# A change to a kernel

A Trainium2 kernel in raw Bass. Each change is traced through the code before it is run; then its result is given, and at the end why.

## The inputs

From the reference program:

~~~python
D_MODEL = 1024
BATCH = 1
SEQ = 256
DEPTH = 1
CHUNK = 64
D_CONV = D_MODEL
CONV_WIDTH = 31
SSM_EXPAND = 2
D_INNER = SSM_EXPAND * D_MODEL
HEAD_DIM = 64
N_SSM_HEADS = D_INNER // HEAD_DIM
D_STATE = 128
N_GROUPS = 4
SSM_CONV_WIDTH = 4
D_XBC = D_INNER + 2 * N_GROUPS * D_STATE
D_FF = ((8 * D_MODEL // 3 + 255) // 256) * 256
IN_COLS = 2 * D_CONV + D_INNER + D_XBC + N_SSM_HEADS + 2 * D_MODEL
NORM_EPS = 1e-6
LN_EPS = 1e-5
DEPTH_2 = 2
N_MIXERS = 2
A_HEADS = 8
A_DK = 128
A_DV = 128
A_CONV = 5
A_W = A_HEADS * A_DK
A_VW = A_HEADS * A_DV
A_CONV_CH = 2 * A_W + A_VW
A_IN = 2 * A_W + 2 * A_VW + 4 * A_HEADS
B_HEADS = 4
B_DK = 128
B_DV = 256
B_RANK = 16
B_TAU = 16.0
B_KW = B_HEADS * B_DK
B_VW = B_HEADS * B_DV
B_IN = 2 * B_KW + 2 * B_VW + 2 * B_RANK
D_FF_2 = 4 * D_MODEL
DEEPNORM_ALPHA = (2 * DEPTH_2) ** 0.25
DEEPNORM_BETA = (8 * DEPTH_2) ** -0.25
RMS_EPS = 1e-6
N_A_LAYERS = (DEPTH_2 + 1) // 2
N_B_LAYERS = DEPTH_2 // 2
F32 = jnp.float32
def setup_inputs(seed=0):
    out = dict(first_inputs(seed))
    for name, value in second_inputs(seed + 1).items():
        if name != "x":
            out[name + "_2"] = value
    return out
def setup_inputs(seed=0):
    import zlib
    import numpy as np
    out = dict(_drawn_inputs(seed))
    spreads = {}
    factors = {'b_ada_mix': 5.066,
     'conv_dw_b': 8.0,
     'conv_ln_w': 3.951,
     'conv_ln_b': 8.0,
     'ssm_conv_b': 8.0,
     'd_skip': 8.0,
     'ssm_norm_w': 2.867,
     'b_ada_ffn': 4.08,
     'a_norm_g_2': 8.0,
     'b_gate_b_2': 5.967,
     'b_norm_g_2': 8.0}
    for name, (base, spread) in spreads.items():
        noise = np.random.default_rng([zlib.crc32(name.encode()), seed]).standard_normal(out[name].shape)
        drawn = base * np.exp(spread * noise) if base else spread * noise
        out[name] = __import__('jax').numpy.asarray(drawn.astype(out[name].dtype))
    for name, factor in factors.items():
        out[name] = (out[name] * factor).astype(out[name].dtype)
    return out
~~~

## The kernel

This version passes the check below. Parts that the changes do not touch are left out, as marked.

~~~python
import math
from contextlib import ExitStack
import concourse.bass as bass
from concourse import mybir
F32 = mybir.dt.float32
F32R = mybir.dt.float32r
I32 = mybir.dt.int32
ALU = mybir.AluOpType
ACT = mybir.ActivationFunctionType
P = 128
T = 256
NT = T // P
D = 1024
DT = D // P
KT = 8
COLS = 256
D_INNER = 2048
NH = 32
# ... lines 19 to 33 left out
class Chain:
    def __init__(self, eng, sem):
        self.eng, self.sem, self.n, self.off = eng, sem, 0, 0
    def link(self, ins):
        self.tick(ins)
        self.wait()
    def tick(self, ins):
        ins.then_inc(self.sem, 1)
        self.n += 1
    def wait(self, back=0):
        self.eng.wait_ge(self.sem, self.n - back + self.off)
    def loop(self, j, per, times):
        self.start, self.per, self.times = self.n, per, times
        self.off = j * per
    def done(self):
        assert self.n - self.start == self.per, (self.n - self.start, self.per)
        self.n, self.off = self.start + self.per * self.times, 0
class Section:
    def __init__(self, name, src, nb, kts=(KT,), lo="vector"):
        self.name, self.src, self.nb, self.kts = name, src, nb, list(kts)
# ... lines 54 to 56 left out
def program(nc, a, out):
# ... lines 58 to 99 left out
    ADA_PLAN = {"ssm_out": (0, 1, 1, 1, 1, 0, 0, 0),
                "ffn_in": (0, 1, 0, 1, 0, 1, 0, 1) + (0,) * 14}
    ADA_FIRST = [("w_ada_mix", b) for b in range(8)]
# ... lines 103 to 109 stand in the diff
        s.pos, s.ada = [], []
        s.g0, s.w0, s.t0, s.o0 = len(order), w, t, o
        s.ahead = before is not None and before.lo == s.lo
        if before:
            before.next = s
        for b in range(s.nb):
            s.pos.append(len(order))
# ... lines 117 to 123 stand in the diff
    before.next = None
    SEC["a_out"].ahead, SEC["a_z"].next = True, None
    for s in SECS:
# ... lines 127 to 133 stand in the diff
    for a_, b_ in zip(SECS, SECS[1:]):
        assert b_.flat or not any(a_.ada[-4:])
    def place(s, b, u):
# ... lines 137 to 155 left out
    with ExitStack() as ctx:
# ... lines 157 to 162 left out
        def sem(name):
            return ctx.enter_context(nc.semaphore(name))
        raw = at("raw", 0, [P, 4, KT, COLS])
# ... lines 166 to 168 left out
        H = at("H", 72, [P, DT, T])
        HH = at("HH", 80, [P, DT, T], F32R)
        HL = at("HL", 88, [P, DT, T], F32R)
# ... lines 172 to 176 left out
        ones = maskf[:, P:2 * P]
# ... lines 178 to 188 left out
        dtt = small("dtt", 2 * NH)
        dat = small("dat", 2 * NH)
        spt = [small(f"spt{i}", 64) for i in range(4)]
# ... lines 192 to 195 left out
        UP = ar("UP", 0, [P, DT, T + CW - 1])
# ... lines 197 to 199 left out
        XBC = ar("XBC", 22, [P, 24, T])
# ... lines 201 to 211 left out
        ADAG = ar("ADAG", 54, [P, D])
# ... lines 213 to 216 left out
        ADR = [ar(f"ADR{i}", (46, 54, 38)[i], [P, 2 * D]) for i in range(ADA_RING)]
        XIN = ar("XIN", 22, [P, NT, D])
        ADA = ar("ADA", 30, [P, 2 * D])
# ... lines 220 to 226 left out
        pm = psum("pm", [P, 4, 512])
        landed = [sem(f"landed{i}") for i in range(4)]
        raw_used = sem("raw_used")
        ada_used = sem("ada_used")
# ... lines 231 to 237 stand in the diff
        ws2 = ar("ws2", 92, [P, DT, NH])
        ws3 = ar("ws3", 93, [P, DT, NH])
        masks = sem("masks")
        par_t, par_ok = sem("par_t"), sem("par_ok")
        silu_c, c_in, c_p = sem("silu_c"), sem("c_in"), sem("c_p")
        ada_part, ada_sum, mod_ok = sem("ada_part"), sem("ada_sum"), sem("mod_ok")
# ... lines 244 to 250 stand in the diff
        block = running.enter_context(nc.Block())
        rows, prow = [], {}
        def param(name, ap, n):
            prow[name] = sum(r[1] for r in rows)
            rows.append((ap, n))
# ... lines 256 to 289 left out
        def ada_src(name, b):
            w = a[name][0].rearrange("(k p) c -> p k c", p=P)
            if b < 8:
                return w[:, b, 0:2 * D]
            return w[:, 2 * (b - 8):2 * (b - 8) + 2, 2 * D:3 * D]
        @block.sync
        def _(sp):
            def slot_free(gb, w):
                if not isinstance(gb, int):
                    sp.wait_ge(raw_used, 2 * (w - 3))
                elif gb >= 4:
                    kind, n = order[gb - 4]
                    if kind == "w":
                        sp.wait_ge(raw_used, 2 * (n + 1))
                    else:
# ... lines 305 to 328 stand in the diff
                slot = place(s, b, u) % 4
                slot_free(s.pos[b] if s.flat else b + s.g0, b + s.w0)
                k = kt_of(s, u)
                if s.name == "ffn_in":
                    src = s.src(2 * j + u // 2, u % 2)
                elif s.chunks == 1:
                    src = s.src(b)
                else:
                    pair = 2 * j + u // 2 if s.chunks == 2 else j
                    k0 = sum(s.kts[:u % s.chunks])
                    src = s.src.rearrange("(k p) c -> p k c", p=P)[:, k0:k0 + k, ds(pair * COLS, COLS)]
                sp.dma_start(raw[:, slot, 0:k, :], src).then_inc(landed[slot], 16)
                for n in s.ada[b] if s.flat else ():
                    if n >= ADA_SIDE:
                        load_ada(n)
            def with_sides(s, b, u, j):
# ... lines 345 to 350 left out
                if w in SIDES:
                    w_, src, off, done = SIDES[w]
                    sp.dma_start(w_[:], src.rearrange("(k p) c -> p k c", p=P)[:, :, off:off + NH]).then_inc(done, 16)
            SIDES = {3: (ws1, w_in, OFF_DT, dt_in), 6: (ws2, a_in, A_BA, x_in), 8: (ws3, b_in, B_GL, x_in)}
            for n, s in enumerate(SECS):
                over_blocks(sp, s, lambda b, u, last, j, s=s: with_sides(s, b, u, j))
            sp.wait_ge(out_sem, 16 * 2)
        def landed_wait(eng, s, b, u):
            gb = place(s, b, u)
            eng.wait_ge(landed[gb % 4], 16 * (gb // 4 + 1) + (0 if s.flat else 4 * (b - u)))
        def split_hi(act, s, b, u, h):
# ... lines 362 to 366 left out
            act.activation(whi[:, (s.t0 + 2 * u + h) % 4, 0:k], raw[:, place(s, b, u) % 4, 0:k, h * P:h * P + P],
                           ACT.Copy).then_inc(hi_ready, 1)
        def split_lo(v, s, b, u, h):
# ... lines 370 to 375 left out
            v.tensor_tensor(wlo[:, slot, 0:k], raw[:, place(s, b, u) % 4, 0:k, h * P:h * P + P],
                            whi[:, slot, 0:k].bitcast(F32), ALU.subtract).then_inc(raw_used, 1)
# ... lines 378 to 496 left out
        NORM = {}
        for n, (name, mean, src) in enumerate(norm_list):
            NORM[name] = (n, mean, sum(m for _, m, _ in norm_list[:n]), src)
        HN = {"mix": 0, "ffn": 1, "final": 2, "gdn": 3, "ln1_0": 4, "ln2_0": 5, "gla": 6, "ln1_1": 7, "ln2_1": 8}
# ... lines 501 to 513 left out
        def norm_pe(pe, name):
            n, mean, nm, src = NORM[name]
# ... lines 516 to 528 left out
        def norm_act(act, name, shift, dst=None, between=None):
            n, mean, nm, src = NORM[name]
            sq = SQ[name]
            act.preload_act_table_set("natural_log_exp_and_others")
            for k in range(DT):
# ... lines 534 to 537 left out
                act.activation(sq[:, k], src[:, k], ACT.Square).then_inc(n_sq, 1)
# ... lines 539 to 542 left out
            for k in range(DT):
                act.wait_ge(n_t, 8 * n + k + 1)
                if name == "conv":
                    act.activation(H[:, k], sq[:, k], ACT.Silu, bias=shift(k)).then_inc(u_s, 1)
                    act.wait_ge(u_s, k + 1)
                    act.activation(UH[:, k], H[:, k], ACT.Copy).then_inc(u_hi, 1)
                else:
                    d_ = (HH if dst is None else dst)[:, k]
                    if shift is None:
                        act.activation(d_, sq[:, k], ACT.Copy).then_inc(n_hh, 1)
                    else:
                        act.activation(d_, sq[:, k], ACT.Identity, bias=shift(k)).then_inc(n_hh, 1)
        def inv_sqrt(act, dst, x, size, eps, done):
            act.activation(dst, x, ACT.Ln, bias=sc[:, eps:eps + 1], scale=1.0 / size).then_inc(ln_ok, 1)
            ln_count[0] += 1
            act.wait_ge(ln_ok, ln_count[0])
            act.activation(dst, dst, ACT.Exp, scale=-0.5).then_inc(done, 1)
        ln_count = [0]
        def norm_dve(v, name, scale, shift, between=None):
            n, mean, nm, src = NORM[name]
# ... lines 563 to 569 left out
            for k in range(DT):
                v.scalar_tensor_tensor(sq[:, k], src[:, k], scale(k), NR[:, 1], ALU.mult, ALU.mult).then_inc(n_t, 1)
# ... lines 572 to 575 left out
            for k in range(DT):
                if name == "conv":
                    v.wait_ge(u_hi, k + 1)
                    v.tensor_tensor(UL[:, k], H[:, k], UH[:, k].bitcast(F32), ALU.subtract).then_inc(u_lo, 1)
                    continue
                v.wait_ge(n_hh, 8 * HN[name] + k + 1)
                if shift is None:
                    v.tensor_tensor(HL[:, k], sq[:, k], HH[:, k].bitcast(F32), ALU.subtract).then_inc(n_hl, 1)
                else:
                    v.scalar_tensor_tensor(HL[:, k], sq[:, k], shift(k), HH[:, k].bitcast(F32), ALU.add, ALU.subtract)\
                     .then_inc(n_hl, 1)
        def norm_pool(pool, name, shift, dst):
            n = NORM[name][0]
            for k in range(DT):
                pool.wait_ge(n_t, 8 * n + k + 1)
                pool.tensor_scalar(dst[:, k], SQ[name][:, k], shift(k) if shift else 0.0, None, ALU.add)\
                    .then_inc(full_ok, 1)
# ... lines 593 to 629 left out
        VT2 = ar("VT2", 8, [P, NT, D])
# ... lines 631 to 638 left out
        W67 = ar("W67", 64, [P, 2, 2, 2 * P], F32R)
        SS = [ar(f"SS{u}", 68 + 2 * u, [P, NT, T]) for u in range(2)]
        W05 = ar("W05", 84, [P, 3, 2, 2 * P], F32R)
# ... lines 642 to 648 stand in the diff
        xbc_ok = sem("xbc_ok")
        xs_t, xs_ok, cb_p, cb_ok = sem("xs_t"), sem("xs_ok"), sem("cb_p"), sem("cb_ok")
        seg_p, e_ok, m_ok, y_p, y_ok = (sem(k) for k in ("seg_p", "e_ok", "m_ok", "y_p", "y_ok"))
# ... lines 652 to 655 left out
        ysq, ysum, ystd, yn, yhi, ylo = (sem(k) for k in ("ysq", "ysum", "ystd", "yn", "yhi", "ylo"))
        mg_ok = sem("mg_ok")
        hid_lo = sem("hid_lo")
# ... lines 659 to 668 stand in the diff
            "p_p", "ps_ok", "v_p", "vw_p", "xy_ok", "xz_ok", "m2_ok"))
        s1_p, vna_ok, vn1, r_p, rh_ok, s2_p, vn2, go_p, go_h, go_sq, hn_p, hr_ok, hn_t = (sem(k) for k in (
            "s1_p", "vna_ok", "vn1", "r_p", "rh_ok", "s2_p", "vn2", "go_p", "go_h", "go_sq", "hn_p", "hr_ok", "hn_t"))
# ... lines 672 to 677 left out
        cs = small("cs", 8)
        cum = small("cum", 2 * NH)
# ... lines 680 to 697 left out
        def ffn_in_pe(pe):
# ... lines 699 to 712 left out
            pe_section(pe, s, hrhs, free=free, after=rest_sums3, ready=(lambda k: pe.wait_ge(n_hh, 8 * HN["ffn"] + k + 1),
                                                                lambda k: pe.wait_ge(n_hl, 8 * HN["ffn"] + k + 1)))
        @block.gpsimd
        def _(pool):
# ... lines 717 to 720 left out
            pool.nop().then_inc(masks, 1)
# ... lines 722 to 734 left out
            pool.nop().then_inc(masks, 1)
            def lo_section(s):
                split_section(pool, split_lo, s, None)
# ... lines 738 to 743 stand in the diff
            pool.wait_ge(ylo, 16)
            for lv in range(7):
                b = 1 << lv
# ... lines 747 to 756 left out
                c.link(pool.tensor_tensor(gm[:, lv], lm[:, 0], lm[:, 1], ALU.add))
            c.link(pool.memset(on128[:], 1.0 / P))
            pool.nop().then_inc(mask2, 1)
# ... lines 760 to 777 left out
            pool.nop().then_inc(gz, 1)
# ... lines 779 to 781 left out
            def sums_to(dst, lv, d):
                b = 1 << lv
                n_ = P // (2 * b)
                c.link(pool.memset(dst.bitcast(F32), 1.0))
                left, right = (dst.rearrange("p (n t b) -> p n t b", t=2, b=b)[:, :, side] for side in range(2))
# ... lines 787 to 797 left out
                    c.link(pool.tensor_copy(W67[:, tk, d, P:], sides[d]))
            pool.nop().then_inc(w_ok, 1)
            norm_pool(pool, "ln2_0", par_col("ln2_b"), X)
# ... lines 801 to 807 stand in the diff
                if n == 4:
                    act.wait_ge(c_p, 1)
                    act.activation(cs[:], pm[:, 2, 0:DT], ACT.Silu).then_inc(silu_c, 1)
                    act.preload_act_table_set("natural_log_exp_and_others")
                act.dma_start(PRW[p0:p0 + m, i, :], ap).then_inc(par_in, 16)
            for q in range(4):
                act.wait_ge(xt_p, q + 1)
                act.activation(X[:, 2 * q:2 * q + 2], acc[:, q].rearrange("p (d t) -> p d t", d=2), ACT.Copy)\
                   .then_inc(x_ok, 1)
            def conv_b_hi():
                for h in range(2):
# ... lines 819 to 827 stand in the diff
                   .then_inc(acc_free, 1)
            split_section(act, split_hi, SEC["conv_b"], conv_b)
            def a_more(b):
                if b == 0:
                    act.preload_act_table_set("natural_log_exp_and_others")
                    act.wait_ge(dt_in, 16 * 6)
                    act.activation(dtb[:, NH:], dtb[:, NH:], ACT.Exp).then_inc(ez, 1)
                    act.activation(gab[:, 16:32], gab[:, 16:32], ACT.Exp).then_inc(ez, 1)
                elif b == 1:
                    act.wait_ge(sp_x, 1)
                    act.activation(spt[2][:], spt[1][:], ACT.Exp, scale=-1.0).then_inc(sp_e, 1)
            split_section(act, split_hi, SEC["conv_a"], None, extra=a_more)
            def conv_first(s, dst, w, bias):
                def evac(b, u, h, j):
                    tile_done(act, s, b, h)
                    act.activation(dst[:, ds(2 * b + h, 1)], acc[:, out_slot(s, u, h), 0:T], ACT.Identity,
# ... lines 844 to 846 left out
            def xbc_more(b):
                if b == 0:
                    act.wait_ge(dat_ok, 1)
                    act.activation(dtt[:], dtt[:], ACT.Ln).then_inc(lnd_ok, 1)
# ... lines 851 to 861 left out
            def xs_copy(g_, tk):
                act.wait_ge(xs_t, 2 * g_ + tk + 1)
                if g_ == 0 and tk == 0:
                    act.wait_ge(dt_p, 1)
                if g_ > 1:
                    act.wait_ge(y_p, 8 * (g_ - 1))
                act.activation(XT[:, g_ % 2, tk], pm[:, 3], ACT.Copy).then_inc(xs_ok, 1)
            def z_more(b):
# ... lines 870 to 879 left out
                if b in (3, 4):
                    for gi in (2 * b - 6, 2 * b - 5):
                        act.wait_ge(cb_p, gi + 1)
                        act.activation(CB[:, gi], pm[:, 2 + gi % 2, 0:3 * P], ACT.Copy).then_inc(cb_ok, 1)
# ... lines 884 to 893 left out
            def gate_raw(q):
                s = SEC["g"]
                tile_done(act, s, q // 2, q % 2)
                act.activation(G[:, q], acc[:, out_slot(s, q // 2 % 4, q % 2), 0:T], ACT.Copy).then_inc(acc_free, 1)
# ... lines 898 to 904 left out
            for q in range(16):
# ... lines 906 to 923 left out
                if q == 14:
                    for k in range(DT):
                        act.wait_ge(n_t, 8 * NORM["conv"][0] + k + 1)
                        act.activation(CT[:, k], CT[:, k], ACT.Silu, bias=pc("conv_ln_b", k)).then_inc(u_s, 1)
                        if k:
                            act.wait_ge(u_s, k)
                            act.activation(UH[:, k - 1], CT[:, k - 1], ACT.Copy).then_inc(u_hi, 1)
                    act.wait_ge(u_s, DT)
                    act.activation(UH[:, DT - 1], CT[:, DT - 1], ACT.Copy).then_inc(u_hi, 1)
            def conv_more(b):
# ... lines 934 to 940 left out
                elif b == 2:
                    act.wait_ge(w_used, SEC["conv_out"].t0 + 4)
                    for k in range(16):
                        if k % 4 == 0:
                            act.wait_ge(yn, k // 4 + 1)
                        act.activation(YH[:, k], XBC[:, k], ACT.Copy, scale=pc("ssm_norm_w", k)).then_inc(yhi, 1)
                    act.activation(G[:, 8:16], G[:, 8:16], ACT.Sigmoid).then_inc(sgate_ok, 1)
            split_section(act, split_hi, SEC["conv_out"], None, extra=conv_more)
            def merged_hi(b):
                if b % 2 and b > 1:
                    for i in (b - 3, b - 2):
                        act.wait_ge(mg_ok, i + 1)
                        act.activation(UH[:, i], H[:, i], ACT.Copy).then_inc(u_hi, 1)
# ... lines 954 to 1050 left out
            for g in range(2):
# ... lines 1052 to 1060 left out
                for lv in range(1, 7):
# ... lines 1062 to 1067 left out
                    for u in range(2):
                        act.wait_ge(p_p, 14 * g + 2 * lv + u + 1)
                        act.activation(PS[u][:], bank(u, 0), ACT.Copy).then_inc(ps_ok, 1)
# ... lines 1071 to 1107 left out
            for d in range(2):
                act.dma_start(gw[16 * d:16 * d + 16, d, :], a["b_gate_w2_2"][0, d]).then_inc(gw_in, 16)
                act.dma_start(gw[NH:NH + 1, d, :], a["b_gate_b_2"][0, d:d + 1]).then_inc(gw_in, 16)
# ... lines 1111 to 1125 left out
            def gate_hi(q):
                act.wait_ge(la_ok, q + 1)
                act.activation(LAH[:, q], LA[:, q], ACT.Copy).then_inc(lh_ok, 1)
            def qk_more(b):
                if b == 1:
                    act.wait_ge(gl_p, 1)
                    act.activation(glt[0:NH], pm[0:NH, 3, 0:T], ACT.Copy).then_inc(gl_ok, 1)
# ... lines 1133 to 1145 left out
            def head_copy(h):
                act.wait_ge(bo_p, h + 1)
                o_ = pm[:, 2].rearrange("p (e t) -> p e t", e=2)
                act.activation(H[:, 2 * h:2 * h + 2], o_, ACT.Copy).then_inc(hc_ok, 1)
                act.activation(SQX[:, 2 * h:2 * h + 2], o_, ACT.Square).then_inc(bo_ok, 1)
            def head_std(i):
                act.wait_ge(l2_sum, 2 * i + 2)
                inv_sqrt(act, RS[:, 2 * i:2 * i + 2], pm[:, 3].rearrange("p (e t) -> p e t", e=2), T, 0, l2_std)
            def heads_hi(i):
                act.wait_ge(hr2_ok, i + 1)
                act.activation(HH[:, 4 * i:4 * i + 4], H[:, 4 * i:4 * i + 4], ACT.Copy).then_inc(n_hh, 4)
# ... lines 1157 to 1178 left out
            for q in range(4):
                act.wait_ge(ot_p, q + 1)
                act.activation(XOUT[:, q // 2, ds((q % 2) * 512, 512)], pm[:, q], ACT.Copy).then_inc(ot_ok, 1)
# ... lines 1182 to 1185 left out
        def _(v):
            c = Chain(v, vchain)
# ... lines 1188 to 1191 left out
            def ada_step(dst, src, k, first, free):
                if first:
                    ins = v.tensor_scalar(dst, src, cs[:, k:k + 1], None, ALU.mult)
                else:
                    ins = v.scalar_tensor_tensor(dst, src, cs[:, k:k + 1], dst, ALU.mult, ALU.add)
                if free:
                    ins.then_inc(ada_used, 1)
# ... lines 1199 to 1232 stand in the diff
                    r = raw[:, gb % 4].rearrange("p k c -> p (k c)")
                if b < 8:
                    ada_step(ADA2A[:], r, b, b == 0, True)
                else:
                    dst = ADA2B[:] if name == "w_ada_mix" else ADAG[:]
                    ada_step(dst, r[:, 0:D], 2 * (b - 8), b == 8, False)
                    ada_step(dst, r[:, D:], 2 * (b - 8) + 1, False, True)
            def b_more(b):
                for n in SEC["conv_b"].ada[b]:
# ... lines 1242 to 1247 left out
            def softplus(n, x, dst):
                ax, e, s_, = spt[1][:, 0:x.shape[1]], spt[2][:, 0:x.shape[1]], spt[3][:, 0:x.shape[1]]
                if n:
                    c.link(v.scalar_tensor_tensor(ax, x, -1.0, x, ALU.mult, ALU.max))
                    v.nop().then_inc(sp_x, 1)
                v.wait_ge(sp_e, n + 1)
                c.link(v.tensor_scalar(ax, e, 2.0, None, ALU.add))
                c.link(v.reciprocal(ax, ax))
                c.link(v.tensor_tensor(e, e, ax, ALU.mult))
                c.link(v.tensor_tensor(s_, e, e, ALU.mult))
                c.link(v.tensor_scalar(ax, s_, 1.0 / 17, None, ALU.mult))
                for k in range(7, 0, -1):
                    c.link(v.scalar_tensor_tensor(ax, ax, 1.0 / (2 * k + 1), s_, ALU.add, ALU.mult))
                c.link(v.scalar_tensor_tensor(ax, ax, 1.0, e, ALU.add, ALU.mult))
                c.link(v.tensor_scalar(ax, ax, 2.0, None, ALU.mult))
                c.link(v.scalar_tensor_tensor(dst, x, 0.0, ax, ALU.max, ALU.add))
            def steps():
                v.wait_ge(dt_p, 1)
                v.wait_ge(dt_in, 16 * 6)
                for tk in range(NT):
                    c.link(v.tensor_tensor(spt[0][:, tk * NH:tk * NH + NH], pm[:, 2, tk * NH:tk * NH + NH],
                                           dtb[:, 0:NH], ALU.add))
                c.link(v.scalar_tensor_tensor(spt[1][:], spt[0][:], -1.0, spt[0][:], ALU.mult, ALU.max))
                v.nop().then_inc(sp_x, 1)
            def log_decays():
                v.wait_ge(ez, 1)
                for tk in range(NT):
                    c.link(v.scalar_tensor_tensor(dat[:, tk * NH:tk * NH + NH], dtt[:, tk * NH:tk * NH + NH], -1.0,
                                                  dtb[:, NH:], ALU.mult, ALU.mult))
                c.link(v.tensor_copy(DATH[:], dat[:]))
                c.link(v.tensor_tensor(DATL[:], dat[:], DATH[:].bitcast(F32), ALU.subtract))
                c.link(v.tensor_scalar(dtt[:], dtt[:], 1e-37, None, ALU.max))
                c.link(v.tensor_copy(dsk[0:64, NH:], dsk[0:64, 0:NH:2]))
                c.link(v.tensor_copy(dsk[64:P, NH:], dsk[64:P, 1:NH:2]))
                v.nop().then_inc(dat_ok, 1)
# ... lines 1283 to 1291 stand in the diff
            v.wait_ge(acc_free, 8 + 4)
            split_section(v, split_lo, SEC["conv_a"], conv_a, extra=a_more)
            v.wait_ge(ada_used, 8 + 8)
            v.nop().then_inc(rest_part, 1)
            TAPS = [(i, w_) for tiles in ((0, 1, 2, 3), (4, 5), (6, 7)) for w_ in range(CW) for i in tiles]
            tapped, sums, late = {}, {}, []
            def taps(n):
                for _ in range(min(n, len(TAPS))):
                    i, w_ = TAPS.pop(0)
                    src, at_ = UP[:, i, w_:w_ + T], slice(i % 2 * T, i % 2 * T + T)
# ... lines 1302 to 1331 left out
            def xbc_more(b):
                taps(2)
                if b == 3:
                    v.wait_ge(cum_p, 1)
                    v.wait_ge(lnd_ok, 1)
                    v.tensor_tensor(cum[:], dtt[:], pm[:, 2, 0:2 * NH], ALU.subtract).then_inc(bias_ok, 1)
# ... lines 1338 to 1341 left out
                    v.nop().then_inc(mod_ok, 1)
# ... lines 1343 to 1349 left out
            v.nop().then_inc(pm_free, 1)
# ... lines 1351 to 1357 left out
            def y_out(q):
                v.wait_ge(y_p, 2 * q + 2)
                yt, half = XBC[:, q], y_bank(q)
                v.scalar_tensor_tensor(half, yt, dsk[:, NH + q:NH + q + 1], half, ALU.mult, ALU.add).then_inc(y_ok, 1)
                v.wait_ge(y_ok, q + 1)
                v.tensor_tensor(yt, half, Z[:, q], ALU.mult).then_inc(yz_ok, 1)
            v.wait_ge(cb_ok, 4)
            for q in range(16):
# ... lines 1366 to 1368 left out
                if TAPS:
                    taps(8)
                    if not TAPS:
                        c.wait()
                        v.nop().then_inc(conv_ok, 1)
# ... lines 1374 to 1383 left out
                elif q == 15:
# ... lines 1385 to 1387 left out
                    for k in range(DT):
                        v.wait_ge(u_hi, k + 1)
                        v.tensor_tensor(UL[:, k], CT[:, k], UH[:, k].bitcast(F32), ALU.subtract).then_inc(u_lo, 1)
# ... lines 1391 to 1399 left out
            def y_low(k):
                v.wait_ge(yhi, k + 1)
                v.scalar_tensor_tensor(YL[:, k], XBC[:, k], pc("ssm_norm_w", k), YH[:, k].bitcast(F32), ALU.mult,
                                       ALU.subtract).then_inc(ylo, 1)
# ... lines 1404 to 1416 left out
            def ssm_out(b, u, h, j):
# ... lines 1418 to 1425 left out
                v.tensor_tensor(H[:, i], H[:, i], gt, ALU.add).then_inc(mg_ok, 1)
            def merged_lo(i):
                v.wait_ge(u_hi, 8 + i + 1)
                v.tensor_tensor(UL[:, i], H[:, i], UH[:, i].bitcast(F32), ALU.subtract).then_inc(u_lo, 1)
            def ssm_more(b):
                for n in SEC["ssm_out"].ada[b]:
                    ada_rest(n - 8)
                if b == 4:
                    v.wait_ge(ada_used, 8 + 12)
                    v.nop().then_inc(rest_part, 1)
                elif b == 6:
                    v.wait_ge(rest_sum, 2)
                    c.link(v.tensor_tensor(MOD[:, 16:24], pm[:, 3, 0:8], pc("b_ada_mix", 16, 8), ALU.add))
                    v.nop().then_inc(mod1_ok, 1)
# ... lines 1440 to 1446 left out
            def residual(s, scale):
                def evac(b, u, h, j):
# ... lines 1449 to 1451 left out
                    if scale is None:
                        v.scalar_tensor_tensor(xt_, xt_, ALPHA, ot, ALU.mult, ALU.add).then_inc(acc_free, 1)
# ... lines 1454 to 1477 left out
            def ffn_more(b):
                for n in SEC["ffn_in"].ada[b]:
                    ada_rest(n - 8)
                if b == 8:
                    v.wait_ge(ada_used, 8 + 16)
                    v.nop().then_inc(rest_part, 1)
                elif b == 14:
                    v.wait_ge(rest_sum, 3)
                    c.link(v.tensor_tensor(MOD[:, 40:48], pm[:, 3, 0:8], pc("b_ada_ffn", 16, 8), ALU.add))
                    v.nop().then_inc(mod3_ok, 1)
            split_section(v, split_lo, SEC["ffn_in"], ffn_up, extra=ffn_more)
            v.nop().then_inc(hid_ok, 1)
# ... lines 1490 to 1492 left out
            def gates():
# ... lines 1494 to 1502 left out
                v.nop().then_inc(ab_in, 1)
            def gcol(t_, d, tk, h):
                return t_[:, tk, h + 8 * d:h + 8 * d + 1]
            def decay_sides(h):
# ... lines 1507 to 1509 left out
                ins.then_inc(gl_l, 1)
                v.tensor_scalar(GM[:, 2 * h], maskb[:, P:2 * P], gcol(gd, 1, 0, h), None, ALU.mult)
                v.tensor_scalar(GM[:, 2 * h + 1], maskf[:, 0:P], gcol(gd, 0, 1, h), None, ALU.mult).then_inc(gm_l, 1)
# ... lines 1513 to 1520 left out
            for q in range(4):
                v.wait_ge(ee_a, q + 1)
# ... lines 1523 to 1526 left out
            v.wait_ge(ab_ok, 1)
# ... lines 1528 to 1530 left out
            for i in range(2):
                q8 = QKV[:, 8 * i:8 * i + 8]
                v.wait_ge(qk_std, i + 1)
                flat = "p k t -> p (k t)"
                c.link(v.scalar_tensor_tensor(q8.rearrange(flat), q8.rearrange(flat), P ** -0.5 if i == 0 else 1.0,
                                              (KSQ if i else SQX)[:].rearrange(flat), ALU.mult, ALU.mult))
# ... lines 1537 to 1543 stand in the diff
            def beta_side(l, u):
                for hh, h in enumerate(heads(l)):
                    for tk in range(NT):
                        s_ = 2 * hh + tk
                        c.tick(v.tensor_scalar(ATT[u][:, s_], EF[:, 2 * h + tk], gcol(bet, 0, tk, h), None, ALU.mult))
                c.wait()
                for hh, h in enumerate(heads(l)):
                    for tk in range(NT):
                        s_ = 2 * hh + tk
                        c.tick(v.scalar_tensor_tensor(ATT[u][:, s_], EG[:, 2 * h + tk], gcol(bet, 1, tk, h), ATT[u][:, s_],
                                                      ALU.mult, ALU.add))
# ... lines 1555 to 1569 left out
            def head_lo(l):
                v.wait_ge(n_hh, 8 * HN["gdn"] + 2 * l + 2)
                v.tensor_tensor(HL[:, 2 * l:2 * l + 2], H[:, 2 * l:2 * l + 2], HH[:, 2 * l:2 * l + 2].bitcast(F32),
                                ALU.subtract).then_inc(n_hl, 2)
            for u in range(2):
                beta_side(u, u)
            for g in range(2):
# ... lines 1577 to 1589 left out
                for u in range(2):
# ... lines 1591 to 1595 left out
                    v.tensor_tensor(pairs_b1(XY[u]), id_b1, by_pair(bank(u, 0)), ALU.subtract).then_inc(xy_ok, 1)
                for lv in range(1, 7):
                    b = 1 << lv
                    for u in range(2):
                        if lv < 6:
                            v.wait_ge(v_p, 10 * g + 2 * (lv - 1) + u + 1)
                            d_ = alternate(XY[u], b)
                            v.tensor_tensor(d_, d_, natural(bank(u, 1), b), ALU.subtract).then_inc(xy_ok, 1)
                        v.wait_ge(vw_p, 12 * g + 2 * (lv - 1) + u + 1)
                        d_ = alternate(XYT[u], b)
                        v.tensor_tensor(d_, d_, natural(bank(u, 2), b), ALU.subtract).then_inc(xz_ok, 1)
# ... lines 1607 to 1647 left out
            v.wait_ge(full_ok, 8 * FULL["final"] + 8)
            split_section(v, split_lo, SEC["a_out"], residual(SEC["a_out"], None))
            norm_dve(v, "ln1_0", par_col("ln1_g"), par_col("ln1_b"))
            def mlp(k):
# ... lines 1652 to 1663 left out
                v.wait_ge(full_ok, 8 * FULL[f"ln1_{k}"] + 8)
# ... lines 1665 to 1667 left out
            def gate_log(q):
                v.wait_ge(lt_e, 3 * q + 3)
                v.scalar_tensor_tensor(LA[:, q], pm[:, q], 0.0, LT[:, q], ALU.min, ALU.subtract).then_inc(la_ok, 1)
            def gate_lo(q):
                v.wait_ge(lh_ok, q + 1)
                v.tensor_tensor(LAL[:, q], LA[:, q], LAH[:, q].bitcast(F32), ALU.subtract).then_inc(ll_ok, 1)
# ... lines 1674 to 1685 left out
            def decayed(g, i):
# ... lines 1687 to 1692 left out
                def with_side(d, step):
                    s_ = e_[:, d]
# ... lines 1695 to 1700 left out
            def take(g, i):
                h, lv = g // 4, g % 4 * 2 + i
                s_ = 9 * h + lv + 1
# ... lines 1704 to 1707 left out
                if lv == 0:
                    v.wait_ge(sc_p, s_)
# ... lines 1710 to 1713 left out
                v.wait_ge(sc_p, s_ + 1)
                if lv < 7:
                    v.wait_ge(s_ok, s_)
                    m = gm[:, lv]
                    mask = bass.AP(tensor=m.tensor, offset=m.offset, ap=[m.ap[0], [0, 2], [1, P]])
                    v.copy_predicated(half_of(ss[:, 0, 0:P]), mask.bitcast(I32), found(s_)).then_inc(s_ok, 1)
                else:
                    cross = ss[:, 0, P:T]
                    cross = bass.AP(tensor=cross.tensor, offset=cross.offset, ap=[cross.ap[0], [P, 2], [1, P]])
                    v.tensor_copy(cross, found(s_)).then_inc(s_ok, 1)
# ... lines 1724 to 1727 left out
            def normed(i):
                c.wait()
                v.wait_ge(l2_std, i + 1)
# ... lines 1731 to 1734 left out
            def heads_lo(i):
                v.wait_ge(n_hh, 8 * HN["gla"] + 4 * i + 4)
                v.wait_ge(hr2_ok, i + 1)
                v.tensor_tensor(HL[:, 4 * i:4 * i + 4], H[:, 4 * i:4 * i + 4], HH[:, 4 * i:4 * i + 4].bitcast(F32),
                                ALU.subtract).then_inc(n_hl, 4)
# ... lines 1740 to 1756 left out
            v.wait_ge(full_ok, 8 * FULL["ln2_0"] + 8)
# ... lines 1758 to 1761 left out
        def _(pe):
# ... lines 1763 to 1776 left out
            for bk in range(2):
                for i in range(4 * bk, min(4 * bk + 4, NPT)):
                    n = min(P, NPAR - P * i)
# ... lines 1780 to 1792 stand in the diff
            pe_section(pe, SEC["conv_b"], hrhs, ready=h_parts("mix"))
            def small_tok(w_, src, done):
                for tk in range(NT):
                    for k in range(DT):
                        m = pe.matmul(pm[:, 2, tk * NH:tk * NH + NH], src[:, k, tk * P:tk * P + P], w_[:, k],
                                      start=k == 0, stop=k == DT - 1)
                m.then_inc(done, 1)
            pe.wait_ge(full_ok, 8 * FULL["mix"] + 8)
            pe.wait_ge(dt_in, 16 * 6)
            small_tok(ws1, H, dt_p)
            pe_section(pe, SEC["conv_a"], hrhs)
            def xbc_more(b):
                if b == 2:
                    pe.wait_ge(dat_ok, 1)
                    pe.matmul(pm[:, 2, 0:2 * NH], maskf[:, 0:P], dat[:], start=True, stop=True).then_inc(cum_p, 1)
# ... lines 1808 to 1871 left out
            for q in range(16):
# ... lines 1873 to 1877 left out
                elif q == 10:
                    pe.wait_ge(xs_ok, 8)
                    pe.wait_ge(conv_ok, 1)
# ... lines 1881 to 1926 left out
            for q in range(4):
                for i in range(4):
                    s_ = 4 * q + i
# ... lines 1930 to 2185 left out
~~~

## The check

Each version is built for the chip and then run in the instruction-level simulator with its race detector on. The run must end, and the outputs must be finite and agree with the reference within bounds. A version can fail by a data race, a semaphore race, a deadlock, NaN or inf, wrong values, a read of memory that it has not written, or a refusal by the build. The simulator fills memory that was never written with NaN and refuses most reads of bytes that still belong to an earlier tile.

## Change 1, to the kernel above

~~~diff
--- before.py
+++ after.py
@@ -103,7 +103,7 @@
     ADA_REST = [("w_ada_ffn", b) for b in range(8)] + [("w_ada_mix", b) for b in range(8, 12)] + \
         [("w_ada_ffn", b) for b in range(8, 12)]
     ADA_SIDE, ADA_RING = 16, 3
-    order = []
+    order = [("ada", n) for n in range(4)]
     w = t = o = 0
     before = None
     for s in SECS:
@@ -117,7 +117,7 @@
             order.append(("w", w + b))
             s.ada.append([])
             for _ in range(ADA_PLAN.get(s.name, (0,) * s.nb)[b]):
-                s.ada[b].append(ADA_SIDE + sum(k == "ada" for k, _ in order))
+                s.ada[b].append(ADA_SIDE - 4 + sum(k == "ada" for k, _ in order))
                 order.append(("ada", s.ada[b][-1]))
         w, t, o = w + s.nb, t + 2 * s.nb, o + 2 * s.nb // s.chunks
         before = s
@@ -127,7 +127,7 @@
         s.hi_ahead = True
         s.lo_done = s.ahead or s.name in ("conv_b", "conv_out", "ffn_in")
     ADA_AT = {n: i for i, (k, n) in enumerate(order) if k == "ada"}
-    assert len(ADA_AT) + ADA_SIDE == len(ADA_FIRST) + len(ADA_REST)
+    assert len(ADA_AT) - 4 + ADA_SIDE == len(ADA_FIRST) + len(ADA_REST)
     for i in range(4):
         SEC["conv_b"].ada[i].append(8 + i)
         SEC["conv_a"].ada[i].append(12 + i)
@@ -231,7 +231,7 @@
         hi_ready = sem("hi_ready")
         w_used = sem("w_used")
         acc_free = sem("acc_free")
-        vchain, achain, gchain = sem("vchain"), sem("achain"), sem("gchain")
+        vchain, gchain = sem("vchain"), sem("gchain")
         par_in, x_in, dt_in = sem("par_in"), sem("x_in"), sem("dt_in")
         ada_in = [sem(f"ada_in{i}") for i in range(ADA_RING)]
         ws1 = ar("ws1", 91, [P, DT, NH])
@@ -244,7 +244,7 @@
         xt_p, x_ok = sem("xt_p"), sem("x_ok")
         n_xc, n_mean, n_sq, n_sum, n_std, n_t, n_hh, n_hl = (sem(f"norm_{k}") for k in
                                                    ("xc", "mean", "sq", "sum", "std", "t", "hh", "hl"))
-        ln_ok, full_ok, conv_ok, o_ok = sem("ln_ok"), sem("full_ok"), sem("conv_ok"), sem("o_ok")
+        ln_ok, full_ok, conv_ok = sem("ln_ok"), sem("full_ok"), sem("conv_ok")
         evac_a = sem("evac_a")
         out_sem = sem("out_sem")
         running = ExitStack()
@@ -305,24 +305,28 @@
                         sp.wait_ge(ada_used, n + 1)
             def load_ada(n):
                 name, b = (ADA_FIRST + ADA_REST)[n]
-                if n < ADA_SIDE:
-                    if n >= ADA_RING:
+                if 4 <= n < ADA_SIDE:
+                    if n >= 4 + ADA_RING:
                         sp.wait_ge(ada_used, n - ADA_RING + 1)
-                    sp.dma_start(ADR[n % ADA_RING][:], ada_src(name, b)).then_inc(ada_in[n % ADA_RING], 16)
+                    sp.dma_start(ADR[(n - 4) % ADA_RING][:], ada_src(name, b)).then_inc(ada_in[(n - 4) % ADA_RING], 16)
                     return
                 gb = ADA_AT[n]
                 slot_free(gb, None)
-                dst = raw[:, gb % 4].rearrange("p k c -> p (k c)").rearrange("p (k c) -> p k c", k=2)
+                dst = raw[:, gb % 4].rearrange("p k c -> p (k c)")
+                if b >= 8:
+                    dst = dst.rearrange("p (k c) -> p k c", k=2)
                 sp.dma_start(dst, ada_src(name, b)).then_inc(landed[gb % 4], 16)
-            load_ada(0)
-            load_ada(1)
+            for n in range(4):
+                load_ada(n)
             sp.dma_start(XIN[:], a["x"][0].rearrange("(t p) d -> p t d", p=P)).then_inc(x_in, 16)
-            load_ada(2)
+            for n in range(4, 7):
+                load_ada(n)
             sp.dma_start(dtb[:, 0:NH], bcast(a["dt_bias"][0], NH)).then_inc(dt_in, 16)
             sp.dma_start(dtb[:, NH:], bcast(a["a_log"][0], NH)).then_inc(dt_in, 16)
             sp.dma_start(dsk[:, 0:NH], bcast(a["d_skip"][0], NH)).then_inc(dt_in, 16)
             sp.dma_start(gab[:, 0:16], bcast(a["a_dt_bias_2"][0].rearrange("d h -> (d h)"), 16)).then_inc(dt_in, 16)
             sp.dma_start(gab[:, 16:32], bcast(a["a_alog_2"][0].rearrange("d h -> (d h)"), 16)).then_inc(dt_in, 16)
+            load_ada(7)
             for n in range(3, 8):
                 load_ada(n)
             def load(s, b, u, j):
@@ -642,7 +646,7 @@
         gw = at("gw", 72, [NH + 1, 2, 512])
         glt = at("glt", 76, [NH + 1, T])
         XOUT = ar("XOUT", 0, [P, NT, D])
-        dt_p, sp_x, sp_e = sem("dt_p"), sem("sp_x"), sem("sp_e")
+        dt_p, sp_x, sp_e, sp_r, dt_ok = (sem(k) for k in ("dt_p", "sp_x", "sp_e", "sp_r", "dt_ok"))
         ez = sem("ez")
         rest_part, rest_sum = sem("rest_part"), sem("rest_sum")
         u_s, u_hi, u_lo = sem("u_s"), sem("u_hi"), sem("u_lo")
@@ -659,10 +663,10 @@
         mask2 = sem("mask2")
         yz_ok, hid_ok = sem("yz_ok"), sem("hid_ok")
         qkv_ok, ba_p, bet_ok, qkn_ok = (sem(k) for k in ("qkv_ok", "ba_p", "bet_ok", "qkn_ok"))
-        l2_sq, l2_sum, l2_std = (sem(k) for k in ("l2_sq", "l2_sum", "l2_std"))
+        l2_sum, l2_std = (sem(k) for k in ("l2_sum", "l2_std"))
         qk_sq, qk_sum, qk_free, qk_std, hs_ok = (sem(k) for k in ("qk_sq", "qk_sum", "qk_free", "qk_std", "hs_ok"))
-        gl_l, gm_l, eg_p, ee_a, ab_p, ab_ok, ab_in, br_p, br_ok, qb_ok = (sem(k) for k in (
-            "gl_l", "gm_l", "eg_p", "ee_a", "ab_p", "ab_ok", "ab_in", "br_p", "br_ok", "qb_ok"))
+        gl_l, gm_l, eg_p, ee_a, ab_p, ab_ok, ab_in, br_p, br_ok = (sem(k) for k in (
+            "gl_l", "gm_l", "eg_p", "ee_a", "ab_p", "ab_ok", "ab_in", "br_p", "br_ok"))
         vt_p, vt_ok, kk_p, kq_p, at_ok, kx_ok, qd_ok, dx_ok, am_ok, id_ok = (sem(k) for k in (
             "vt_p", "vt_ok", "kk_p", "kq_p", "at_ok", "kx_ok", "qd_ok", "dx_ok", "am_ok", "id_ok"))
         p_p, ps_ok, v_p, vw_p, xy_ok, xz_ok, m2_ok = (sem(k) for k in (
@@ -738,6 +742,20 @@
             pool.wait_ge(mod0_ok, 1)
             pool.wait_ge(n_hl, 8)
             norm_pool(pool, "mix", mod_col(0), H)
+            ax, e, s_ = spt[1][:], spt[2][:], spt[3][:]
+            pool.wait_ge(sp_r, 1)
+            c.link(pool.tensor_tensor(e, e, ax, ALU.mult))
+            c.link(pool.tensor_tensor(s_, e, e, ALU.mult))
+            c.link(pool.tensor_scalar(ax, s_, 1.0 / 17, None, ALU.mult))
+            for k in range(7, 0, -1):
+                c.link(pool.tensor_scalar(ax, ax, 1.0 / (2 * k + 1), None, ALU.add))
+                c.link(pool.tensor_tensor(ax, ax, s_, ALU.mult))
+            c.link(pool.tensor_scalar(ax, ax, 1.0, None, ALU.add))
+            c.link(pool.tensor_tensor(ax, ax, e, ALU.mult))
+            c.link(pool.tensor_scalar(ax, ax, 2.0, None, ALU.mult))
+            c.link(pool.tensor_scalar(e, spt[0][:], 0.0, None, ALU.max))
+            c.link(pool.tensor_tensor(dtt[:], e, ax, ALU.add))
+            pool.nop().then_inc(dt_ok, 1)
             lo_section(SEC["xbc"])
             lo_section(SEC["z"])
             lo_section(SEC["g"])
@@ -801,7 +819,6 @@
             norm_pool(pool, "ln1_1", par_col("ln1_b", 8), X)
         @block.scalar
         def _(act):
-            c = Chain(act, achain)
             act.dma_start(CIN[:], vec(a["c"][0])).then_inc(c_in, 16)
             act.preload_act_table_set("silu_and_others")
             for n, (ap, p0, i, m) in enumerate(pieces):
@@ -819,9 +836,6 @@
                     split_hi(act, SEC["conv_b"], 0, 0, h)
             act.wait_ge(ada_used, 1)
             norm_act(act, "mix", mod_col(0), between=conv_b_hi)
-            def o_hi(i):
-                act.wait_ge(o_ok, i + 1)
-                act.activation(HH[:], H[:], ACT.Copy).then_inc(n_hh, 8)
             def conv_b(b, u, h, j):
                 tile_done(act, SEC["conv_b"], b, h)
                 act.activation(G[:, ds(2 * b + h, 1)], acc[:, out_slot(SEC["conv_b"], u, h), 0:T], ACT.Sigmoid)\
@@ -1199,34 +1213,38 @@
                 else:
                     c.link(ins)
             for n, (name, b) in enumerate(ADA_FIRST):
-                v.wait_ge(ada_in[n % ADA_RING], 16 * (n // ADA_RING + 1))
+                if n < 4:
+                    v.wait_ge(landed[n], 16)
+                    r = raw[:, n].rearrange("p k c -> p (k c)")
+                else:
+                    v.wait_ge(ada_in[(n - 4) % ADA_RING], 16 * ((n - 4) // ADA_RING + 1))
+                    r = ADR[(n - 4) % ADA_RING][:]
                 if n:
                     v.wait_ge(ada_used, n)
-                ada_step(ADA[:], ADR[n % ADA_RING][:], b, b == 0, True)
-            v.wait_ge(ada_used, len(ADA_FIRST))
-            v.nop().then_inc(ada_part, 1)
+                if n < 7:
+                    ada_step(ADA[:], r, b, b == 0, True)
+            for half in range(2):
+                cols_ = slice(half * D, half * D + D)
+                v.scalar_tensor_tensor(ADA[:, cols_], r[:, cols_], cs[:, 7:8], ADA[:, cols_], ALU.mult, ALU.add)\
+                 .then_inc(ada_used if half else ada_part, 1)
             for bk in range(2):
                 v.wait_ge(par_t, bk + 1)
                 m = min(512, NPAR - 512 * bk)
                 v.tensor_copy(par[:, 512 * bk:512 * bk + m], pm[:, 2 * bk, 0:m]).then_inc(par_ok, 1)
             split_lo(v, SEC["conv_b"], 0, 0, 0)
-            v.wait_ge(ada_sum, 1)
+            v.wait_ge(ada_sum, 2)
             v.wait_ge(par_ok, 2)
             c.link(v.tensor_tensor(MOD[:, 0:16], pm[:, 3, 0:16], pc("b_ada_mix", 0, 16), ALU.add))
             c.link(v.scalar_tensor_tensor(MOD[:, 8:16], MOD[:, 8:16], 1.0, pc("norm_mix_w", 0, 8), ALU.add, ALU.mult))
             v.nop().then_inc(mod0_ok, 1)
             norm_dve(v, "mix", mod_col(8), mod_col(0), lambda: split_lo(v, SEC["conv_b"], 0, 0, 1))
-            def o_lo(i, name):
-                v.nop().then_inc(o_ok, 1)
-                v.wait_ge(n_hh, 8 * HN[name] + 8)
-                v.tensor_tensor(HL[:], H[:], HH[:].bitcast(F32), ALU.subtract).then_inc(n_hl, 8)
             def ada_rest(n):
                 name, b = ADA_REST[n]
                 n8 = n + len(ADA_FIRST)
                 v.wait_ge(ada_used, n8)
                 if n8 < ADA_SIDE:
-                    v.wait_ge(ada_in[n8 % ADA_RING], 16 * (n8 // ADA_RING + 1))
-                    r = ADR[n8 % ADA_RING][:]
+                    v.wait_ge(ada_in[(n8 - 4) % ADA_RING], 16 * ((n8 - 4) // ADA_RING + 1))
+                    r = ADR[(n8 - 4) % ADA_RING][:]
                 else:
                     gb = ADA_AT[n8]
                     v.wait_ge(landed[gb % 4], 16 * (gb // 4 + 1))
@@ -1283,9 +1301,13 @@
             def a_more(b):
                 if b == 0:
                     steps()
-                elif b == 2:
-                    softplus(0, spt[0][:, 0:2 * NH], dtt[:])
+                elif b == 1:
+                    v.wait_ge(sp_e, 1)
+                    c.link(v.tensor_scalar(spt[1][:], spt[2][:], 2.0, None, ALU.add))
+                    c.link(v.reciprocal(spt[1][:], spt[1][:]))
+                    v.nop().then_inc(sp_r, 1)
                 elif b == 3:
+                    v.wait_ge(dt_ok, 1)
                     log_decays()
                 for n in SEC["conv_a"].ada[b]:
                     ada_rest(n - 8)
@@ -1537,7 +1559,6 @@
                 if i == 0:
                     v.wait_ge(br_ok, 4)
                     c.link(v.tensor_tensor(QB[:], QKV[:, 0:8], QB[:], ALU.mult))
-                    v.nop().then_inc(qb_ok, 1)
             v.nop().then_inc(qkn_ok, 1)
             v.wait_ge(vt_p, 4)
             v.wait_ge(mask2, 1)
@@ -1780,13 +1801,14 @@
                     m = pe.transpose(pm[:, 2 * bk, (i % 4) * P:(i % 4) * P + n], PRW[0:n, i, :], ident[0:n, 0:n])
                 m.then_inc(par_t, 1)
             def ada_sums(n, src, done, i0=0):
-                for i in range(n):
-                    m = pe.matmul(pm[:, 3, i:i + 1], src[:, i0 + i * P:i0 + i * P + P], ones[:, 0:1], start=True, stop=True)
+                for i in range(i0, i0 + n):
+                    m = pe.matmul(pm[:, 3, i:i + 1], src[:, i * P:i * P + P], ones[:, 0:1], start=True, stop=True)
                 m.then_inc(done, 1)
-            for _ in range(8):
+            for _ in range(6):
                 pe.matmul(acc[:, 3, 0:T], ones, maskf[:, 0:T], start=True, stop=True)
-            pe.wait_ge(ada_part, 1)
-            ada_sums(16, ADA, ada_sum)
+            for half in range(2):
+                pe.wait_ge(ada_used if half else ada_part, 8 if half else 1)
+                ada_sums(8, ADA, ada_sum, 8 * half)
             def h_parts(name):
                 return (lambda k: pe.wait_ge(n_hh, 8 * HN[name] + k + 1),
                         lambda k: pe.wait_ge(n_hl, 8 * HN[name] + k + 1))
~~~

### Trace

**Step 1. Hunks in order.**
- `order` starts with four ada entries, and `ADA_SIDE - 4 + sum(...)` and the assert follow it. This touches raw slots 0 to 3 and the positions of all later weight blocks.
- The semaphores `achain`, `o_ok`, `l2_sq` and `qb_ok` go, with ACT's chain, `o_hi` and `o_lo`. `sp_r` and `dt_ok` arrive.
- `load_ada` sends chunks 0 to 3 to raw slots with `landed`, and chunks 4 to 15 to `ADR[(n - 4) % 3]` with `ada_in`.
- The initial loads become 0 to 3, x, 4 to 6, five small loads, and 7. The unchanged loop `for n in range(3, 8): load_ada(n)` follows.
- The softplus polynomial moves to Pool, on `spt` and `dtt`.
- The vector loop reads raw or ADR. Its last chunk is split in halves, with `ada_part` and `ada_used` incremented.
- `a_more` is split over blocks 1 and 3.
- The PE runs six warmups and two groups of sums into `pm` bank 3.

**Step 2. Counts in `order`.** `ADA_PLAN` gives 4 chunks in ssm_out and 4 in ffn_in. The new assert is 12 - 4 + 16 = 24, against 8 + 16 = 24. The first planned chunk is numbered 16 - 4 + 4 = 16, and the last is 23. `ADA_AT[0..3]` is 0..3. The first weight block has position 4, slot 0, and its landed target is 16*(4//4+1) = 32. The numbering agrees with one ada load per slot before it.

**Step 3. Shapes of the first chunks.** `ada_src(name, b)` for b < 8 is `w[:, b, 0:2 * D]`, [128, 2048]. A raw slot is 8*256 = 2048 floats, flattened by `"p k c -> p (k c)"`. The `b >= 8` case keeps the two-row view. Both fit.

**Step 4. The SP queue by hand.**
- Chunks 0 to 3: gb = 0..3 and `slot_free(gb, None)` takes neither branch, so there is no wait. Each `landed[n]` will get 16.
- Chunks 4, 5 and 6: the test `n >= 4 + ADA_RING` is n >= 7, so there is no wait. They write ADR[0], ADR[1] and ADR[2], and each `ada_in` gets 16.
- `load_ada(7)`: `sp.wait_ge(ada_used, 5)`, then a DMA of chunk 7 into ADR[0], with `ada_in[0]` += 16.
- Does the remaining loop then issue anything new? Its trips are n = 3, 4, 5, 6, 7, and every one has already been issued. The hunk prints those two lines as context, so they stand in the new program.

**Step 5. The repeated chunk 3.** n = 3 gives gb = 3, and no wait again. The DMA rewrites raw slot 3 and adds a second 16 to `landed[3]`. SP has already passed `ada_used >= 5`, and the vector loop increments in turn through `v.wait_ge(ada_used, n)`, so the read of slot 3 for n = 3 is over. That read is not hit. The next user of slot 3 is position 7. `slot_free(7, ...)` looks at `order[3] = ("ada", 3)` and waits for `ada_used >= 4`, which already holds. The weight DMA can therefore be in flight beside the duplicate. Both write slot 3, and the target of 32 on `landed[3]` can be met without the weight data.

**Step 6. The repeated chunk 4.** n = 4 takes the ring branch without a wait. It writes ADR[0] straight after the DMA of chunk 7 into ADR[0]. Does queue order help? The Trainium skill's DMA page says that two DMAs through one engine or queue are not ordered in their writes and that only the completion semaphore orders them. SP waits on no `ada_in`. Two writes of different data to ADR[0] are unordered. The vector side waits for n = 7 with 16*((7-4)//3+1) = 32 on `ada_in[0]`. The initial 16 plus partial increments of both transfers can reach 32, so the read of ADR[0] races with writes too.

**Step 7. The repeated chunks 5, 6 and 7.**
- Chunk 5 goes to ADR[1] again, with only `ada_used >= 5` behind it. That value means step n = 4 is complete. The vector engine then starts step n = 5, which reads ADR[1] by `ada_step(ADA[:], r, b, ...)` until `ada_used` is 6. Nothing orders the DMA write with this read. This holds even if queue-ordered DMAs were counted as ordered.
- Chunk 6 does the same to ADR[2], against the read at n = 6, which ends at `ada_used` 7.
- Chunk 7 waits for `ada_used >= 5` again and writes ADR[0] a third time.
- The extra 16s leave `ada_in[1]` at 32 before chunk 8 arrives. `ada_rest` for n8 = 8 waits on `ada_in[1]` for 16*(4//3+1) = 32, already met by the duplicate. It could read the old chunk 5, so values would also suffer.

**Step 8. The vector loop's split end.** At n = 7 the first half increments `ada_part`, and the second takes `ada_used` to 8. Columns 0:1024 and 1024:2048 are disjoint, and both halves follow `v.wait_ge(ada_used, 7)`. PE waits for 1 on `ada_part`, then for 8 on `ada_used`, with source columns `i * P` for i = 0..7 and 8..15. Each group writes its own columns of bank 3, and `ada_sum` reaches 2, which the vector wait matches. `start=True` clears bits, not data, and no group accumulates. This part closes.

**Step 9. Softplus on Pool.** `steps()` writes `spt[0]` and `spt[1]` and raises `sp_x`. ACT writes `spt[2]` and raises `sp_e`. The vector engine waits for it, rewrites `spt[1]` with linked steps and raises `sp_r`. Pool waits for `sp_r`, links every operation, and raises `dt_ok` before `log_decays`. All operands are SBUF, so the rule that GpSimd has no PSUM access is kept. The `tensor_scalar` add followed by a multiply reproduces the former fused step. Pool's earlier waits belong to the mix norm, which precedes conv_a, so no cycle appears.

**Step 10. Removed names.** The printed waits on `o_ok` lived only in the removed helpers. The printed `qb_ok` had only its increment. Uses of `l2_sq` and `achain` in omitted parts cannot be checked.

**Step 11. Weighing.** The duplicate loads are issued on every run once `ada_used` reaches 5. The first unordered pair met is chunk 7 against repeated chunk 4 in ADR[0]. The next is repeated chunk 5 against the vector read of ADR[1]. The same duplicates put unordered increments on `ada_in` and `landed`, so a semaphore race is the near rival; wrong values rank behind. Memory writes precede completion increments, so the forecast is a data race.

Verdict before the run: it fails with a data race (chance of passing: 4 in 100).

### Result

The version failed with a data race.

~~~text
RaceCondition: Single-core race (core 0)
WRITE(ADR0_93) without proper synchronization with prior op WRITE(ADR0_93) that updates ada_in0 to 32, but this WRITE only waited on ada_in0 >= 16. Both are SDMA packets (numbered per (queue, engine) ring, over the whole run, in the order their producers registered them): prior is packets on HWDGE queue of SP (qSPDynamicHW) engines 0,1,2,3,4,5,6,7,8,9,10,11,12,13,14,15 (#13 on engine 0); current is packets on HWDGE queue of SP (qSPDynamicHW) engines 0,1,2,3,4,5,6,7,8,9,10,11,12,13,14,15 (#15 on engine 0): same ring (engine 0), but no packet from #13 up to (not including) #15 carries DMB or WB, [cut]
Prior Instruction I-124 :  SP DMACopy wait:S[ada_used]>=5 out=[dt.float32@ADR0_93_set:[[2048, 128], [1, 2048]]] in=[dt.float32@in_w_ada_mix_set+2752512:[[3072, 128], [1, 2048]]] queue=qSPDynamicHW mode=Copy oob_is_err=True cce_op=AluOpType.bypass single_packet=False ant_dge_precooked=True  update:S[ada_in0]+=16
Current Instruction I-126 :  SP DMACopy out=[dt.float32@ADR0_93_set:[[2048, 128], [1, 2048]]] in=[dt.float32@in_w_ada_mix_set+1572864:[[3072, 128], [1, 2048]]] queue=qSPDynamicHW mode=Copy oob_is_err=True cce_op=AluOpType.bypass single_packet=False ant_dge_precooked=True  update:S[ada_in0]+=16
~~~

## Trying a fix

Step 6 found it: I-124 is chunk 7 into `ADR[0]`, I-126 repeated chunk 4. Chunk 7 raises `ada_in0` to 32, and the repeat waited on only 16. The kept loop `range(3, 8)` must go, since every chunk it names already has its load.

~~~diff
--- before.py
+++ after.py
@@ -328,6 +328,4 @@
             sp.dma_start(gab[:, 16:32], bcast(a["a_alog_2"][0].rearrange("d h -> (d h)"), 16)).then_inc(dt_in, 16)
             load_ada(7)
-            for n in range(3, 8):
-                load_ada(n)
             def load(s, b, u, j):
                 slot = place(s, b, u) % 4
~~~

Each chunk is loaded once. `ada_in[0]` gets 16 from chunk 4 and 32 from chunk 7, which waits for `ada_used` 5; `landed[3]` holds 16 until weights come. Chunk 8 then raises `ada_in[1]` to its 32. What remains is the first fault's cover: the ring's new order against tiles sharing 38 to 62, or the wait for `sp_e` moved to block 1. Both look ordered, though left-out lines bear on them. Chance of passing: 88 in 100.

The patched version passed the check.

The run confirms that without the leftover loop the data race is gone and no second fault follows in the simulator; the patched version was not run on a chip. The patch cures the fault and gives up no overlap and no part of the change. Dropping `load_ada(7)` and narrowing the loop to `range(7, 8)` would issue the same loads. The forecast's "Both look ordered" guessed at left-out lines; no run tested those hunks alone.

## Why change 1 failed

The Trainium skill's page "DMA: Bandwidth & Descriptors" gives the rule: a shared queue does not order two writes, and only the full completion semaphore does. Before the change, only chunks 0, 1 and 2 were loaded ahead of the loop, so each chunk was issued once, and each ring reuse waited on `ada_used` for the slot's previous read. Harm on a chip is real in principle, though not run.

The trace in hindsight. The trace's forecast was right, and steps 4 and 6 decided it. There are two slips. Step 6 says the repeat comes "straight after the DMA of chunk 7", but the repeated chunk 3 is issued between them. Step 7 says the repeated chunk 7 writes `ADR[0]` "a third time", but it is the fourth write, after chunk 4, chunk 7 and the repeated chunk 4. Steps 7 and 11 also pass over a pair: the repeated chunk 5 is unordered with the first load of chunk 5 in `ADR[1]`, because `ada_used >= 5` shows only that chunk 4 was consumed; chunk 6 in `ADR[2]` is alike. The further faults in steps 5 and 7 (`landed[3]` reaching 32 early, the overwrite of `ADR[1]`, `ada_in[1]` at 32 before chunk 8) were not reported; the patched version has none of them, because the loop is gone. The pass also settles step 10's doubt about removed names in left-out lines, and supports steps 8 and 9 for the simulator only.

To carry over. When a change adds earlier calls to a loader, list every call that remains, including loops in unchanged context, and check that each chunk is issued once. A DMA that rewrites a ring slot must be ordered after the earlier DMA's full completion and after the slot's last read. The wait may be direct or, as with `ada_used`, on a consumer that itself waited for the data; sharing a queue does not order the writes.
